# A change to a kernel

A Trainium2 kernel in raw Bass. Each change is traced through the code before it is run; then its result is given, and at the end why.

## The inputs

From the reference program:

~~~python
D_MODEL = 1024
BATCH = 1
SEQ = 2048
DEPTH = 1
MIX_WIDTH = D_MODEL
GLA_HEADS = 4
GLA_DV = (MIX_WIDTH // 2) // GLA_HEADS
GLA_DK = GLA_DV // 2
GLA_GATE_RANK = 16
GLA_GATE_NORM = 16.0
GLA_CHUNK = 16
RET_HEADS = 4
RET_DK = (MIX_WIDTH // 2) // RET_HEADS
RET_DV = RET_DK
RET_CHUNK = 128
ROPE_BASE = 10000.0
N_EXPERTS = 32
TOP_K = 4
D_EXPERT = D_MODEL
SWIGLU_LIMIT = 7.0
SWIGLU_ALPHA = 1.702
EPS = 1e-6
GLA_QK = GLA_HEADS * GLA_DK
GLA_VW = GLA_HEADS * GLA_DV
RET_QK = RET_HEADS * RET_DK
RET_VW = RET_HEADS * RET_DV
MIX_IN = 2 * GLA_QK + 2 * GLA_VW + GLA_GATE_RANK + 2 * RET_QK + 2 * RET_VW
kernel_name = 'hymba_gla_retnet_moe_adaln'
_drawn_inputs = setup_inputs
def setup_inputs(seed: int = 0) -> dict:
    key = jax.random.key(seed)
    ks = jax.random.split(key, 24)
    f32 = jnp.float32
    L, D, E, F = DEPTH, D_MODEL, N_EXPERTS, D_EXPERT
    nrm = lambda k, shape, fan: jax.random.normal(k, shape, f32) * (fan ** -0.5)
    x = jax.random.normal(ks[0], (BATCH, SEQ, D), f32)
    c = jax.random.normal(ks[1], (BATCH, D), f32)
    positions = (jnp.arange(SEQ, dtype=jnp.int32)[None, :]
                 + jax.random.randint(ks[2], (BATCH, 1), 0, 1024, dtype=jnp.int32))
    return {
        'x': x,
        'c': c,
        'positions': positions,
        'w_ada': nrm(ks[3], (L, D, 6 * D), D),
        'b_ada': 0.02 * jax.random.normal(ks[4], (L, 6 * D), f32),
        'norm1': 1.0 + 0.05 * jax.random.normal(ks[5], (L, D), f32),
        'w_in': nrm(ks[6], (L, D, MIX_IN), D),
        'w_gk2': nrm(ks[7], (L, GLA_GATE_RANK, GLA_QK), GLA_GATE_RANK),
        'b_gk': 0.1 * jax.random.normal(ks[8], (L, GLA_QK), f32),
        'gla_onorm': 1.0 + 0.05 * jax.random.normal(ks[9], (L, GLA_DV), f32),
        'ret_onorm': 1.0 + 0.05 * jax.random.normal(ks[10], (L, RET_DV), f32),
        'w_out': nrm(ks[11], (L, MIX_WIDTH, D), MIX_WIDTH),
        'norm2': 1.0 + 0.05 * jax.random.normal(ks[12], (L, D), f32),
        'w_router': nrm(ks[13], (L, D, E), D),
        'b_router': 0.01 * jax.random.normal(ks[14], (L, E), f32),
        'w_gu': nrm(ks[15], (L, E, D, 2 * F), D),
        'b_gu': 0.02 * jax.random.normal(ks[16], (L, E, 2 * F), f32),
        'w_down': nrm(ks[17], (L, E, F, D), F),
        'b_down': 0.02 * jax.random.normal(ks[18], (L, E, D), f32),
        'norm_f': 1.0 + 0.05 * jax.random.normal(ks[19], (D,), f32),
    }
def setup_inputs(seed=0):
    import zlib
    import numpy as np
    out = dict(_drawn_inputs(seed))
    spreads = {}
    factors = {'b_router': 2.673, 'b_gu': 6.905, 'b_down': 8.0}
    for name, (base, spread) in spreads.items():
        noise = np.random.default_rng([zlib.crc32(name.encode()), seed]).standard_normal(out[name].shape)
        drawn = base * np.exp(spread * noise) if base else spread * noise
        out[name] = __import__('jax').numpy.asarray(drawn.astype(out[name].dtype))
    for name, factor in factors.items():
        out[name] = (out[name] * factor).astype(out[name].dtype)
    return out
~~~

## The kernel

This version passes the check below. Parts that the changes do not touch are left out, as marked.

~~~python
from contextlib import ExitStack
import numpy as np
import concourse.bass as bass
from concourse import mybir
P = 128
F32 = mybir.dt.float32
F32R = mybir.dt.float32r
I32 = mybir.dt.int32
ALU = mybir.AluOpType
ACT = mybir.ActivationFunctionType
AX_X = mybir.AxisListType.X
D = 1024
S = 2048
NT = S // P
KD = D // P
N = 512
EPS = 1e-6
GH, GDK, GDV, RANK = 4, 64, 128, 16
RH, RDK = 4, 128
GATE_NORM = 16.0
SUB = 32
# ... lines 22 to 30 left out
HALF, HR = GT, P // 2
# ... lines 32 to 36 left out
PIECES = 4
SK = KD // PIECES
# ... lines 39 to 44 left out
class Kit:
    def __init__(self, nc, ctx, phase):
        self.nc, self.ctx, self.phase, self.signals = nc, ctx, phase, []
    def sb(self, name, shape, dt=F32):
        return self.ctx.enter_context(self.nc.sbuf_tensor(f"{self.phase}_{name}", shape, dt))
    def ps(self, name, shape):
        return self.ctx.enter_context(self.nc.psum_tensor(f"{self.phase}_bank_{name}", shape, F32))
# ... lines 52 to 54 left out
    def sems(self, names):
        return [self.sem(n) for n in names.split()]
# ... lines 57 to 59 left out
class Steps:
    def __init__(self, eng, sem, per_turn=0):
        self.eng, self.sem, self.per_turn, self.base, self.n = eng, sem, per_turn, 0, 0
    def turn(self, i):
        self.base, self.n = i * self.per_turn, 0
    def __call__(self, ins, wait=True):
        ins.then_inc(self.sem, 1)
# ... lines 67 to 75 left out
def for_tiles(eng, step):
    for u in range(2):
        step(u, u, 0)
    with eng.Fori(1, NT // 2 - 1) as j:
        for u in range(2):
            step(j * 2 + u, u, j)
    for u in range(2):
        step(NT - 2 + u, u, NT // 2 - 1)
# ... lines 84 to 94 left out
def expert_piece(A, expert, n):
    c, rows = n // PIECES, slice(n % PIECES * SK, (n % PIECES + 1) * SK)
    w, col = (A["w_gu"], (c % 2) * D + (c // 2) * N) if c < 4 else (A["w_down"], (c - 4) * N)
    return w.rearrange("o e (s p) n -> p (o e) s n", p=P)[:, bass.ds(expert, 1), rows, col:col + N]
def row(ap, n=P):
    return ap.rearrange("o n -> (o n)").partition_broadcast(n)
def constants():
# ... lines 102 to 105 left out
    parts["ones"] = np.ones((P, P))
# ... lines 107 to 115 left out
    half = RDK // 2
# ... lines 117 to 127 left out
        n += a.shape[1]
    return np.concatenate([np.asarray(a, np.float32) for a in parts.values()], axis=1), at
CONST_AT = constants()[1]
CONST_SHARED = CONST_AT["inv_freq"][0]
GAMMA_TILE = [float(np.exp(P * np.log(1.0 - 2.0 ** (-5.0 - h)))) for h in range(RH)]
def modulation_programs(nc, k, A, keep):
    FIRST, ORDER = 4, (0, 2, 1, 3)
    HK = KD // 2
    w = k.sb("w_ada", [P, FIRST, KD, N])
# ... lines 137 to 150 stand in the diff
        "silu_ready acc_full acc_read sum_step sum_ready ssq_done")
    ssq, rs = keep["ssq"], keep["rs"]
    root_done, x_half = keep["root_done"], keep["x_half"]
    w_in = [[k.sem(f"w_in{n}{half}") for half in range(2)] for n in range(FIRST)]
    w_dram = rows_of(A["w_ada"])
    ones, ident = keep["const"]("ones"), keep["const"]("ident")
    def sync(sp):
        sp.dma_start(c_row[:], A["c"].rearrange("o (s p) -> (o s) p", p=P)).then_inc(c_in, 16)
        sp.dma_start(keep["const_all"][:], A["const"][:, 0:CONST_SHARED]).then_inc(const_in, 16)
        for i in range(2):
            sp.dma_start(x[:, i], tiles_of(A["x"])[:, i:i + 1]).then_inc(keep["x_first"][i], 16)
        for n in ORDER:
            for half in range(2):
                rows = slice(half * HK, (half + 1) * HK)
                sp.dma_start(w[:, n, rows], w_dram[:, rows, n * N:(n + 1) * N]).then_inc(w_in[n][half], 16)
        col = w_in_column(0)
        for half, landed in enumerate(keep["raw_first"][0:2]):
            rows = slice(half * HK, (half + 1) * HK)
            sp.dma_start(keep["w_raw"][:, 0, rows], rows_of(A["w_in"])[:, rows, col:col + N]).then_inc(landed, 16)
# ... lines 170 to 184 stand in the diff
            nc.scalar.activation(squares[:], x[:, i], ACT.Square, accum_out=ssq[:, i:i + 1]).then_inc(ssq_done, 1)
            act.wait_ge(ssq_done, i + 1)
        nc.scalar.activation(rs[:], ssq[:], ACT.Sqrt, scale=1.0 / D, bias=keep["const"]("eps")).then_inc(root_done, 1)
    def vector(dve):
        step = Steps(dve, dve_step)
        dve.wait_ge(exp_done, 1)
        step(nc.vector.tensor_scalar(den[:], neg[:], 1.0, None, ALU.add))
        step(nc.vector.reciprocal(neg[:], den[:]))
        nc.vector.tensor_tensor(silu_row[:], c_row[:], neg[:], ALU.mult).then_inc(row_ready, 1)
        dve.wait_ge(row_turned, 1)
        step(nc.vector.tensor_copy(silu[:], turned[:, 0:KD]))
        for s in range(HK):
            nc.vector.tensor_scalar(silu_rep[:, s], ones, silu[:, s:s + 1], None, ALU.mult).then_inc(silu_ready, 1)
        rinv = keep["rinv"]
        def weighted_sum(j, n):
            dve.wait_ge(w_in[n][1], 16)
            if j:
                dve.wait_ge(acc_full, j)
            for s in range(HK, KD):
                if s == HK:
                    ins = nc.vector.tensor_scalar(total[:], w[:, n, s], silu[:, s:s + 1], None, ALU.mult)
                else:
                    dve.wait_ge(sum_step, j * (HK - 1) + s - HK)
                    ins = nc.vector.scalar_tensor_tensor(out=total[:], in0=w[:, n, s], scalar=silu[:, s:s + 1],
                                                         in1=total[:], op0=ALU.mult, op1=ALU.add)
# ... lines 210 to 224 stand in the diff
                                                in1=A1[:, cols], op0=ALU.mult, op1=ALU.mult))
            nc.vector.tensor_tensor(x[:, i, cols], x[:, i, cols], sh1[:, cols], ALU.add).then_inc(x_half[i][half], 1)
        for j, n in enumerate(ORDER):
            weighted_sum(j, n)
            evacuate(j, n)
            if j == 0:
                dve.wait_ge(root_done, 1)
                step(nc.vector.reciprocal(rinv[:], rs[:]))
            if n == 2:
                for i in range(2):
                    modulated(i, 0)
        modulated(0, 1)
        keep["last_half"] = lambda: modulated(1, 1)
    def tensor(pe):
# ... lines 239 to 251 stand in the diff
                keep["first_transposes"](0)
    return sync, scalar, vector, tensor
def projection_programs(nc, k, A, keep):
    HT = NT // 2
    CHUNKS, QUARTERS = 2 * NC_IN, 4
    QROWS = KD // QUARTERS
    raw = keep["w_raw"]
    hhi, hlo = (k.sb(n, [P, KD, HT, P], F32R) for n in ("h_hi", "h_lo"))
    MODS, PIECES = 4, 2
# ... lines 261 to 269 left out
    gap = max(0, keep["small_bytes"] - 4 * (2 * N * 2 + 2 * N + N + N + KD * RANK + KD * P))
# ... lines 271 to 280 left out
    HALF = RDK // 2
# ... lines 282 to 284 left out
    pos_ready, pos_turned, angle_step, angle_ready, sin_done = k.sems(
# ... lines 286 to 294 left out
    piece_used, mod_full, mod_b_in, mod_ready, mod_out = k.sems("piece_used mod_full mod_b_in mod_ready mod_out")
    post_step, post_done = k.sems("post_step post_done")
    C_SILU, C_Q, C_K, C_V = (C_GG // N, C_RG // N), C_RQ // N, C_RK // N, C_RV // N
    C_POST = (C_Q, C_K, C_V)
    tp = k.ps("tp", [P, 2, KD, P])
    acc = k.ps("acc", [P, 2, N])
    racc, mod_ps = k.ps("racc", [P, N]), k.ps("mod", [P, N])
    sq_done, dve_step, h_ready, t_done, hi_done, lo_done = k.sems(
        "sq_done dve_step h_ready t_done hi_done lo_done")
    whi_done, wlo_done, mm_done, acc_read, r_done, r_read, rank_in, rank_set, rhi_done, rlo_done = k.sems(
        "whi_done wlo_done mm_done acc_read r_done r_read rank_in rank_set rhi_done rlo_done")
# ... lines 306 to 310 left out
    def gpsimd(pool):
# ... lines 312 to 326 left out
        def load_mod(n):
            cols = slice((n + MODS) * N, (n + MODS + 1) * N)
            for s in range(KD):
                if n * KD + s >= PIECES:
                    pool.wait_ge(piece_used, n * KD + s - PIECES + 1)
                pool.dma_start(w_ada[:, s % PIECES], w_ada_t[:, s, cols]).then_inc(piece_in[s % PIECES], 16)
                if s == 3:
# ... lines 334 to 336 left out
                    pool.dma_start(mod[:], row(A["b_ada"][:, cols])).then_inc(mod_b_in, 16)
# ... lines 338 to 341 left out
        for half in range(2):
# ... lines 343 to 349 left out
            if half == 0:
# ... lines 351 to 354 left out
                pool.dma_start(keep["h2"][S:ROWS, :].rearrange("r (a n) -> r a n", n=P),
                               zeros.to_broadcast([P, D // P, P])).then_inc(keep["zero_out"], 16)
# ... lines 357 to 366 left out
    def scalar(act):
# ... lines 368 to 370 left out
        def split_hi(g):
# ... lines 372 to 377 left out
            for q in range(QUARTERS):
                rows = slice(q * QROWS, (q + 1) * QROWS)
                nc.scalar.copy(whi[:, g % 2, rows], raw[:, g % 2, rows]).then_inc(whi_done, 1)
        def square(half, i):
# ... lines 382 to 386 left out
            nc.scalar.activation(rs[:, i % 2:i % 2 + 1], ssq[:, i % 2:i % 2 + 1], ACT.Sqrt, scale=1.0 / D,
                                 bias=keep["const"]("eps")).then_inc(sq_done, 1)
        def h_hi(half, i):
# ... lines 390 to 392 left out
            for b in range(2):
                nc.scalar.copy(hhi[:, 4 * b:4 * b + 4, i], tp[:, i % 2, 4 * b:4 * b + 4]).then_inc(hi_done, 1)
        def evacuate(half, c, i):
            act.wait_ge(mm_done, (half * NC_IN + c) * HT + i + 2)
            act.wait_ge(out_done[i % 2], ((half * NC_IN + c) * (HT // 2) + i // 2 + 1) * 16)
            if c in (C_Q, C_K):
                scale = keep["xi_zeta"][:, 0:RH] if c == C_Q else keep["xi_zeta"][:, RH:2 * RH]
                for h in range(RH):
                    cols = slice(h * RDK, (h + 1) * RDK)
                    ins = nc.scalar.activation(stage[:, i % 2, cols], acc[:, i % 2, cols], ACT.Identity,
                                               scale=scale[:, h:h + 1])
                ins.then_inc(acc_read, 1)
            else:
                nc.scalar.activation(stage[:, i % 2], acc[:, i % 2],
                                     ACT.Silu if c in C_SILU else ACT.Identity).then_inc(acc_read, 1)
        def first_split(q):
            rows = slice(q * QROWS, (q + 1) * QROWS)
            if q % 2 == 0:
                act.wait_ge(keep["raw_first"][q // 2], 16)
            nc.scalar.copy(whi[:, 0, rows], raw[:, 0, rows]).then_inc(whi_done, 1)
        def first_h_hi(b):
            act.wait_ge(t_half if b == 0 else t_done, 1 if b == 0 else 3)
            nc.scalar.copy(hhi[:, 4 * b:4 * b + 4, 0], tp[:, 0, 4 * b:4 * b + 4]).then_inc(hi_done, 1)
# ... lines 416 to 422 left out
        for half in range(2):
            for c in range(NC_IN):
# ... lines 425 to 427 left out
                for i in range(HT):
# ... lines 429 to 439 left out
                    if c == 0 and i == 5:
                        act.wait_ge(rank_in, 16)
                        act.wait_ge(rank_set, 1)
                        nc.scalar.copy(rhi, rraw[:]).then_inc(rhi_done, 1)
# ... lines 444 to 447 left out
                for b in range(2 if c == 0 else 0):
                    act.wait_ge(r_done, half * 2 + b + 1)
                    act.wait_ge(glr_out, (half * 2 + b + 1) * 16)
                    nc.scalar.copy(glr_stage[:], racc[0:2 * RANK, :]).then_inc(r_read, 1)
    def sync(sp):
        with sp.Fori(0, 2) as half:
            for c in range(NC_IN):
                for i in range(HT):
                    if c in C_POST:
                        sp.wait_ge(post_done, (half * len(C_POST) + c - C_Q) * HT + i + 1)
                    else:
                        sp.wait_ge(acc_read, (half * NC_IN + c) * HT + i + 3)
# ... lines 460 to 467 left out
    def vector(dve):
        step = Steps(dve, dve_step)
        post = Steps(dve, post_step, HT * (2 * 6 + 2))
        def split_lo(g, quarters=range(QUARTERS)):
            if g >= 2:
                dve.wait_ge(mm_done, (g - 1) * HT + 1)
            for q in quarters:
                rows = slice(q * QROWS, (q + 1) * QROWS)
                dve.wait_ge(whi_done, g * QUARTERS + q + 1)
                nc.vector.tensor_tensor(wlo[:, g % 2, rows], raw[:, g % 2, rows], whi[:, g % 2, rows],
                                        ALU.subtract).then_inc(wlo_done, 1)
        def make_h(half, i):
            s = i % 2
            dve.wait_ge(sq_done, half * HT + i + 1)
            step(nc.vector.reciprocal(rinv[:, s:s + 1], rs[:, s:s + 1]))
            last = nc.vector.scalar_tensor_tensor(out=x[:, s], in0=x[:, s], scalar=rinv[:, s:s + 1],
                                                  in1=keep["A1"][:], op0=ALU.mult, op1=ALU.mult)
            step(last)
            nc.vector.tensor_tensor(x[:, s], x[:, s], keep["sh1"][:], ALU.add).then_inc(h_ready, 1)
# ... lines 487 to 529 left out
        for half in range(2):
# ... lines 531 to 541 left out
            def mod_piece(m, s):
                q = m * KD + s
                dve.wait_ge(piece_in[s % PIECES], ((half * MODS + m) * (KD // PIECES) + s // PIECES + 1) * 16)
                if s == 0:
                    ins = nc.vector.tensor_scalar(mod_sum[:], w_ada[:, 0], keep["silu"][:, 0:1], None, ALU.mult)
                else:
                    dve.wait_ge(piece_used, half * MODS * KD + q)
                    ins = nc.vector.scalar_tensor_tensor(out=mod_sum[:], in0=w_ada[:, s % PIECES],
                                                         scalar=keep["silu"][:, s:s + 1], in1=mod_sum[:],
                                                         op0=ALU.mult, op1=ALU.add)
                ins.then_inc(piece_used, 1)
# ... lines 553 to 556 left out
            def rotate(c, i):
# ... lines 558 to 561 left out
                dve.wait_ge(acc_read, (half * NC_IN + c) * HT + i + 3)
# ... lines 563 to 571 left out
            def center(c, i):
                st = stage[:, i % 2].rearrange("p (h d) -> p h d", h=RH)
                dve.wait_ge(acc_read, (half * NC_IN + c) * HT + i + 3)
# ... lines 575 to 607 left out
    def tensor_counts(pe):
        pe.sem_inc(mm_done, 1)
        pe.sem_inc(lo_done, 4)
        pe.sem_inc(acc_read, 2)
        pe.sem_inc(r_read, 1)
    def tensor(pe):
# ... lines 614 to 624 left out
        for half in range(2):
            for c in range(NC_IN):
# ... lines 627 to 629 left out
                for i in range(HT):
# ... lines 631 to 634 left out
                    pe.wait_ge(acc_read, (half * NC_IN + c) * HT + i + 1)
                    for s in range(KD):
# ... lines 637 to 644 left out
                        mm = split_product(nc, acc[:, i % 2], hhi[:, s, i], hlo[:, s, i], whi[:, g % 2, s],
# ... lines 646 to 653 left out
                    if i == 0 and c - 2 in range(MODS):
                        pe.wait_ge(piece_used, (half * MODS + c - 1) * KD)
                        pe.wait_ge(mod_ready, half * MODS + c - 1)
                        nc.tensor.matmul(mod_ps[:], keep["const"]("ones"), mod_sum[:], start=True,
# ... lines 658 to 663 left out
                        for h in (hhi, hlo):
                            mm = nc.tensor.matmul(racc[:], rank[:, s], h[:, s, t0:t0 + HT // 2],
                                                  start=(s == 0 and h is hhi), stop=(s == KD - 1 and h is hlo))
                    mm.then_inc(r_done, 1)
    return sync, gpsimd, scalar, vector, tensor, tensor_counts
def phase_entry(nc, k, A, keep):
    keep["root_done"], keep["mod_over"], keep["pos_in"] = k.sems("root_done mod_over pos_in")
    keep["raw_first"], keep["x_first"] = k.sems("raw_first0 raw_first1 raw_first2"), k.sems("x_first0 x_first1")
    keep["x_half"] = [[k.sem(f"x_half{i}{half}") for half in range(2)] for i in range(2)]
    with ExitStack() as ctx:
        km = Kit(nc, ctx, "mod")
        modulation = modulation_programs(nc, km, A, keep)
        keep["small_bytes"] = 4 * (4 * P + KD // 2 * P + 2 * D + D + N + D // 2)
    k.signals += km.signals
    projection = projection_programs(nc, k, A, keep)
    with nc.Block() as block:
        @block.sync
        def _(sp):
            modulation[0](sp)
            projection[0](sp)
        @block.gpsimd
        def _(pool):
            projection[1](pool)
        @block.scalar
        def _(act):
# ... lines 689 to 699 left out
def phase_mixer(nc, k, A, keep):
# ... lines 701 to 710 left out
    o_out = k.sb("o_out", [P, 2, D])
# ... lines 712 to 714 left out
    w_out_in, g1_in, w_gated, w_hi_done, w_lo_done = k.sems("w_out_in g1_in w_gated w_hi_done w_lo_done")
# ... lines 716 to 727 left out
    R = k.sb("ret_state", [P, RH, RDK])
    oc, sq = k.sb("oc", [P, 2, 8, GDV]), k.sb("sq", [P, 8, GDV])
    var, lnv, r8 = (k.sb(n, [P, 8]) for n in ("var", "lnv", "r8"))
    b_run, b_gT, b_q, b_k, b_gs, b_sc, b_go, b_ro = (k.ps(n, [P, N]) for n in "run gT q k gs sc go ro".split())
# ... lines 732 to 734 left out
    glr_in, glr_set, setup_dma, pool_set, wait_carrier = k.sems("glr_in glr_set setup_dma pool_set wait_carrier")
# ... lines 736 to 748 left out
    with nc.Block() as block:
        @block.sync
        def _(sp):
# ... lines 752 to 792 left out
            def step(i, u, j):
                if has(i, 1):
                    load_values(i + 1, 1 - u)
                if has(i, 2):
                    load_early(i + 2, u)
                if not is_tile(i, 0):
                    store(i - 1, 1 - u)
                if has(i, 1):
                    load_gates(i + 1, 1 - u)
            for_tiles(sp, step)
# ... lines 803 to 806 left out
        def _(pool):
# ... lines 808 to 828 left out
            def step(i, u, j):
                if has(i, 1):
                    k_up(i + 1, 1 - u, j + u)
                if has(i, 3):
                    low_rank(i + 3)
                gate_weights(u, j)
# ... lines 835 to 840 left out
            for_tiles(pool, step)
        @block.scalar
        def _(act):
            load_ln_exp(nc)
            def logs(t):
# ... lines 846 to 851 left out
                nc.scalar.activation(az_l[:], az_e[:], ACT.Ln, bias=const("ones")[:, 0:1]).then_inc(ev["ln"], 1)
            def sums(t):
# ... lines 854 to 856 left out
                nc.scalar.copy(bs[:], b_run[:]).then_inc(ev["bs"], 1)
# ... lines 858 to 866 left out
            def turned(t, u):
# ... lines 868 to 870 left out
                nc.scalar.copy(rqT[:, u], heads(b_q[:], RH))
                nc.scalar.copy(rkT[:, u], heads(b_k[:], RH)).then_inc(ev["rqT"], 1)
# ... lines 873 to 879 left out
            def gla_out(t, u):
# ... lines 881 to 883 left out
                nc.scalar.copy(oc[:, u, 0:GH], heads(b_go[:], GH)).then_inc(ev["og"], 1)
                act.wait_ge(ev["og"], t + 3)
                for h in range(GH):
                    ins = nc.scalar.activation(sq[:, h], oc[:, u, h], ACT.Square, accum_out=var[:, h:h + 1])
                ins.then_inc(ev["sqg"], 1)
            def ret_out(t, u):
# ... lines 890 to 892 left out
                nc.scalar.copy(oc[:, u, GH:2 * GH], heads(b_ro[:], RH))
                nc.scalar.activation(sq[:, GH:2 * GH], heads(b_ro[:], RH), ACT.Square).then_inc(ev["orr"], 1)
            def step(i, u, j):
                if has(i, 1):
                    exps(i + 1, 1 - u)
                if not is_tile(i, 0):
                    roots(i - 1)
                if has(i, 2):
                    logs(i + 2)
                gla_out(i, u)
                if has(i, 2):
                    sums(i + 2)
                ret_out(i, u)
                if has(i, 1):
                    turned(i + 1, 1 - u)
                act.wait_ge(w_gated, i + 1)
                at = bass.ds(j, 1)
                nc.scalar.activation(w_hi[:, u, at], w_out[:, u, at], ACT.Identity, scale=o_norm[:, u:u + 1]
                                     ).then_inc(w_hi_done, 1)
# ... lines 912 to 914 left out
            turned(0, 0)
            logs(1)
            sums(1)
            for_tiles(act, step)
            roots(NT - 1)
        @block.vector
        def _(dve):
# ... lines 922 to 930 left out
            def differences(t):
# ... lines 932 to 938 left out
                for c in range(NSUB):
                    ref = c * SUB + SUB // 2 - 1
                    ins = nc.vector.tensor_tensor(dk[:, :, kfrom[c]:kfrom[c] + kcols[c]], bp[:, :, 0:kcols[c]],
                                                  bp[:, :, ref:ref + 1].to_broadcast([P, PAIR, kcols[c]]), ALU.subtract)
                ins.then_inc(ev["d"], 1)
            def decayed(t, u):
# ... lines 945 to 954 left out
                for h in range(2):
                    rows = slice(h * GDK, (h + 1) * GDK)
                    nc.vector.scalar_tensor_tensor(out=qt[rows, :, :, h].rearrange("p a c t -> p (a c) t"),
                                                   in0=eq[rows], scalar=MOST_EXP,
                                                   in1=b_gT[rows, 0:2 * P].rearrange("p (c t) -> p c t", t=SUB),
# ... lines 960 to 963 left out
            def output(t, u, j):
# ... lines 965 to 967 left out
                for h in range(2 * GH):
                    gate = (GG if h < GH else RG - GH * GDV) + h * GDV
                    ins = nc.vector.scalar_tensor_tensor(out=o_out[:, u, h * GDV:(h + 1) * GDV], in0=oc[:, u, h],
                                                         scalar=r8[:, h:h + 1], in1=late[:, u, gate:gate + GDV],
                                                         op0=ALU.mult, op1=ALU.mult)
                ins.then_inc(ev["out"], 1)
            def step(i, u, j):
                now, last = i + 3, i + 2
                dve.wait_ge(ev["gs"], now)
                dve.wait_ge(ev["go"], last)
                for c in range(NSUB):
                    cols = slice(c * SUB, (c + 1) * SUB)
                    ins = nc.vector.tensor_tensor(
                        sg[0:kcols[c], :, cols], heads(b_gs[:], GH)[0:kcols[c], :, cols],
                        const("causal_scaled")[0:kcols[c], cols].unsqueeze(1).to_broadcast([kcols[c], GH, SUB]), ALU.mult)
                ins.then_inc(ev["sg"], 1)
                dve.wait_ge(ev["rs"], now)
                dve.wait_ge(ev["ro"], last)
                nc.vector.tensor_tensor(sr[:], heads(b_sc[:], RH), heads(const("decay"), RH), ALU.mult).then_inc(ev["sr"], 1)
                if has(i, 1):
                    decayed(i + 1, 1 - u)
                if has(i, 2):
                    log_decay(i + 2)
                if not is_tile(i, 0):
                    output(i - 1, 1 - u, j - 1 + u)
                dve.wait_ge(ev["gu"], now)
                dve.wait_ge(ev["go"], now)
                for h in range(GH):
                    pr, rows = h // 2, slice((h % 2) * GDK, (h % 2 + 1) * GDK)
                    cols = slice((h % 2) * GDV, (h % 2 + 1) * GDV)
                    ins = nc.vector.scalar_tensor_tensor(
                        out=St[rows, pr, cols], in0=St[rows, pr, cols], scalar=eb[rows, u, (pr + 1) * P - 1:(pr + 1) * P],
                        in1=b_gu[rows, pr * 2 * GDV + cols.start:pr * 2 * GDV + cols.stop], op0=ALU.mult, op1=ALU.add)
                ins.then_inc(ev["gS"], 1)
                dve.wait_ge(ev["ru"], now)
                dve.wait_ge(ev["ro"], now)
                for h in range(RH):
                    ins = nc.vector.scalar_tensor_tensor(out=R[:, h], in0=R[:, h], scalar=GAMMA_TILE[h],
                                                         in1=b_ru[:, h * RDK:(h + 1) * RDK], op0=ALU.mult, op1=ALU.add)
                ins.then_inc(ev["rR"], 1)
                if has(i, 2):
                    differences(i + 2)
                dve.wait_ge(ev["orr"], now)
                dve.wait_ge(ev["lnv"], last)
                nc.vector.tensor_reduce(var[:, GH:2 * GH], sq[:, GH:2 * GH], AX_X, ALU.add).then_inc(ev["red"], 1)
                if not is_tile(i, 0):
                    out_weights_lo(i - 1, 1 - u, j - 1 + u)
# ... lines 1015 to 1024 left out
            for_tiles(dve, step)
# ... lines 1026 to 1028 left out
        def _(pe):
# ... lines 1030 to 1056 left out
            def step(i, u, j):
# ... lines 1058 to 1078 left out
                for c in range(PAIR):
                    cols = slice(c * 2 * GDV, (c + 1) * 2 * GDV)
                    nc.tensor.matmul(b_go[:, cols], qe[:, u, c], St[:, c], start=True, stop=False, skip_group_check=True)
# ... lines 1082 to 1112 left out
            for_tiles(pe, step)
def routing_programs(nc, k, A, keep):
# ... lines 1115 to 1120 left out
    col, half = k.sb("col", [P, 8]), k.sb("half", [P, 2])
# ... lines 1122 to 1126 left out
    bd3 = k.sb("b_down_split", [3 * E, D], F32R)
    sh2, A2 = (k.sb(n, [P, D]) for n in ("sh2", "A2"))
    o, x = k.sb("o", [P, 2, D]), k.sb("x", [P, 2, D])
    ohi, olo = (k.sb(n, [P, 2, KD, P], F32R) for n in ("o_hi", "o_lo"))
    x2 = k.sb("x2", [P, 2, D])
    h2, yi = k.sb("h2", [P, D]), k.sb("yi", [P, 2, D])
# ... lines 1133 to 1139 left out
    best, top = k.sb("best", [P, 8]), k.sb("top", [P, 8])
# ... lines 1141 to 1144 left out
    sm, wt = k.ps("sm", [P, N]), k.ps("wt", [P, N])
    keep["fields"] = wt[0:1, 0:FIELDS * (NG + 2)]
    acc, tp, tq = k.ps("acc", [P, 2, N]), k.ps("tp", [P, KD, P]), k.ps("tq", [P, KD, P])
    names = ("x2a rkr t1 ohi olo mma mm x2 sq lnv rs h2 t2 h2t lg lgs ex W mask rk wt wtc bd yi rec stored").split()
    ev = {n: k.sem("ev_" + n) for n in names}
    setup_dma, pool_set, dve_step, h2_out, place_out, empty_set, empty_out = k.sems(
# ... lines 1151 to 1153 left out
    first_in, first_hi, first_lo, bd_gated, bd_hi, bd_lo = k.sems("first_in first_hi first_lo bd_gated bd_hi bd_lo")
    wait_carrier, table_ready, table_t = k.sems("wait_carrier table_ready table_t")
# ... lines 1156 to 1163 left out
    def sync(sp):
# ... lines 1165 to 1173 left out
        sp.dma_start(br[:], row(A["b_router"])).then_inc(setup_dma, 16)
# ... lines 1175 to 1178 left out
        sp.dma_start(norm2[:], row(A["norm2"])).then_inc(setup_dma, 16)
# ... lines 1180 to 1222 left out
    def scalar(act):
        act.sem_inc(h2_out, 16)
        load_ln_exp(nc)
        def first_weights_hi(n):
            act.wait_ge(first_in, RAW * 16)
            nc.scalar.copy(first[:, 0, n * SK:(n + 1) * SK], raw[:, n]).then_inc(first_hi, 1)
        def split_hi(t, u):
            act.wait_ge(ev["t1"], t + 3)
            act.wait_ge(ev["mm"], t + 1)
            for b in range(2):
                nc.scalar.copy(ohi[:, u, 4 * b:4 * b + 4], tp[:, 4 * b:4 * b + 4]).then_inc(ev["ohi"], 1)
        def weights_t(t):
            act.wait_ge(ev["wt"], t + 3)
            act.wait_ge(ev["bd"], t + 2)
            nc.scalar.copy(wT[:], wt[0:3 * E, 0:P]).then_inc(ev["wtc"], 1)
        def step(i, u, j):
            now, last = i + 3, i + 2
            act.wait_ge(ev["x2"], now)
            nc.scalar.activation(squares, x2[:, u], ACT.Square, accum_out=ssq[:]).then_inc(ev["sq"], 1)
            act.wait_ge(ev["sq"], now)
            nc.scalar.activation(lnv[:], ssq[:], ACT.Ln, scale=1.0 / D, bias=const("eps")).then_inc(ev["lnv"], 1)
            act.wait_ge(ev["lnv"], now)
            act.wait_ge(ev["h2"], last)
            nc.scalar.activation(rs[:], lnv[:], ACT.Exp, scale=-0.5).then_inc(ev["rs"], 1)
            if not (isinstance(i, int) and i >= NT - 2):
                split_hi(i + 2, u)
            if is_tile(i, NT - 1):
                for n in range(2):
                    first_weights_hi(n)
            act.wait_ge(ev["h2"], now)
            act.dma_start(h2_t[:, bass.ds(i, 1)], h2[:]).then_inc(h2_out, 16)
            act.wait_ge(ev["t2"], now)
            act.wait_ge(ev["lg"], last)
            for b in range(2):
                ins = nc.scalar.copy(h2T[:, 4 * b:4 * b + 4], tq[:, 4 * b:4 * b + 4])
            ins.then_inc(ev["h2t"], 1)
            if is_tile(i, NT - 1):
                for n in range(2, PIECES):
                    first_weights_hi(n)
            act.wait_ge(ev["lgs"], now)
            act.wait_ge(ev["W"], last)
            nc.scalar.activation(ex[:], lg[:], ACT.Exp, bias=neg[:]).then_inc(ev["ex"], 1)
            weights_t(i)
# ... lines 1266 to 1268 left out
        nc.scalar.copy(bd3[:], bd).then_inc(bd_hi, 1)
        for_tiles(act, step)
        act.wait_ge(h2_out, 16 * (NT + 1))
        act.sem_inc(rows_left, 1)
    def vector(dve):
# ... lines 1274 to 1286 left out
        def first_weights_lo(n):
            dve.wait_ge(first_hi, n + 1)
            rows = slice(n * SK, (n + 1) * SK)
            nc.vector.tensor_tensor(first[:, 1, rows], raw[:, n], first[:, 0, rows], ALU.subtract).then_inc(first_lo, 1)
# ... lines 1291 to 1295 left out
        def residual(t, u, j, c):
            dve.wait_ge(ev["mm" if c else "mma"], t + 3)
            dve.wait_ge(x_in[u], (j + 1) * 16)
            cols = slice(c * N, (c + 1) * N)
            nc.vector.tensor_tensor(x2[:, u, cols], acc[:, c], x[:, u, cols], ALU.add).then_inc(ev["x2" if c else "x2a"], 1)
# ... lines 1301 to 1327 left out
        def step(i, u, j):
            now, last = i + 3, i + 2
            own.base, own.n = SETUP + (0 if is_tile(i, 0) else i * PER - BEFORE), 0
            residual(i, u, j, 1)
            if not is_tile(i, 0):
                first_rows(i - 1, 1 - u, j - 1 + u)
            dve.wait_ge(ev["rs"], now)
            dve.wait_ge(ev["t2"], last)
            dve.wait_ge(h2_out, (i + 1) * 16)
            own(nc.vector.scalar_tensor_tensor(out=h2[:], in0=x2[:, u], scalar=rs[:], in1=A2[:], op0=ALU.mult,
                                               op1=ALU.mult))
            nc.vector.tensor_tensor(h2[:], h2[:], sh2[:], ALU.add).then_inc(ev["h2"], 1)
            if not (isinstance(i, int) and i >= NT - 2):
                split_lo(i + 2, u)
            if not is_tile(i, NT - 1):
                residual(i + 1, 1 - u, j + u, 0)
            if not is_tile(i, 0):
                list_places(i - 1, 1 - u)
            if is_tile(i, NT - 1):
                for n in range(2):
                    first_weights_lo(n)
            dve.wait_ge(ev["lg"], now)
            own(nc.vector.tensor_tensor(lg[:], sm[:, 0:E], br[:], ALU.add))
            dve.sem_inc(wait_carrier, 1)
            own(nc.vector.max(best[:], lg[:]))
            nc.vector.tensor_scalar(neg[:], best[:, 0:1], -1.0, None, ALU.mult).then_inc(ev["lgs"], 1)
            own(nc.vector.memset(best[:, TOPK:8], NOWHERE))
            dve.sem_inc(wait_carrier, 1)
            own(nc.vector.match_replace(lr[:], best[:], lg[:], -NOWHERE))
            nc.vector.tensor_tensor(mask[:], lr[:], lg[:], ALU.not_equal).then_inc(ev["mask"], 1)
            dve.wait_ge(ev["mask"], now)
            dve.wait_ge(ev["ex"], now)
            dve.wait_ge(ev["wt"], last)
            own(nc.vector.tensor_tensor(W[:], ex[:], mask[:], ALU.mult))
            own(nc.vector.tensor_reduce(den[:], W[:], AX_X, ALU.add))
            own(nc.vector.reciprocal(den[:], den[:]))
            own(nc.vector.tensor_scalar(W[:], W[:], den[:], None, ALU.mult))
            own(nc.vector.tensor_copy(W3[:, 0:2], W[:].unsqueeze(1).to_broadcast([P, 2, E])))
            nc.vector.tensor_tensor(W3[:, 2], W[:], W3[:, 0], ALU.subtract).then_inc(ev["W"], 1)
            assert own.n == PER - (BEFORE if is_tile(i, 0) else 0), own.n
# ... lines 1368 to 1371 left out
        for_tiles(dve, step)
        own.base, own.n = SETUP + NT * PER - BEFORE, 0
# ... lines 1374 to 1391 left out
        for i, turned in enumerate((gT, tT, hT)):
            fin(nc.vector.tensor_copy(turned[:], wt[0:E, i * P:(i + 1) * P]))
        dve.sem_inc(table_ready, 1)
        dve.wait_ge(table_t, 2)
        for i, sums in enumerate((cumg, cumt, cumh)):
# ... lines 1397 to 1434 left out
    def tensor(pe):
# ... lines 1436 to 1442 left out
        def product(t, u, c, s0=0, s1=KD):
# ... lines 1444 to 1446 left out
            for s in range(s0, s1):
                at = c * GH + s % GH
                mm = split_product(nc, acc[:, c], ohi[:, u, s], olo[:, u, s], w_hi[:, s // GH, at], w_lo[:, s // GH, at],
# ... lines 1450 to 1452 left out
        def step(i, u, j):
            now, last = i + 3, i + 2
            more = not is_tile(i, NT - 1)
            if more:
                product(i + 1, 1 - u, 0, 0, 2)
            if not (isinstance(i, int) and i >= NT - 2):
                transposed(i + 2, u, j + 1)
            if more:
                product(i + 1, 1 - u, 0, 2, KD)
            pe.wait_ge(ev["h2"], now)
            pe.wait_ge(ev["h2t"], last)
            pe.wait_ge(ev["yi"], last)
            for s in range(KD):
                mm = nc.tensor.transpose(tq[:, s], h2[:, s * P:(s + 1) * P], ident)
            mm.then_inc(ev["t2"], 1)
            if more:
                product(i + 1, 1 - u, 1, 0, 2)
            pe.wait_ge(ev["h2t"], now)
            pe.wait_ge(ev["lgs"], last)
            pe.wait_ge(ev["rkr"], last)
            for s in range(KD):
                mm = nc.tensor.matmul(sm[:, 0:E], h2T[:, s], wr[:, s], start=(s == 0), stop=(s == KD - 1))
            mm.then_inc(ev["lg"], 1)
            if more:
                product(i + 1, 1 - u, 1, 2, KD - 1)
            pe.wait_ge(ev["mask"], now)
            nc.tensor.matmul(sm[:, E:2 * E], const("before"), mask[:], start=True, stop=True)
            nc.tensor.matmul(sm[:, 2 * E:3 * E], const("ones"), mask[:], start=True, stop=True).then_inc(ev["rk"], 1)
            pe.wait_ge(ev["W"], now)
            pe.wait_ge(ev["wtc"], last)
            nc.tensor.transpose(wt[0:3 * E, 0:P], W3[:].bitcast(F32).rearrange("p a e -> p (a e)"), ident
                                ).then_inc(ev["wt"], 1)
            if more:
                product(i + 1, 1 - u, 1, KD - 1, KD)
            pe.wait_ge(ev["wtc"], now)
            for c in range(2):
                mm = nc.tensor.matmul(tq[:, 4 * c:4 * c + 4].rearrange("p s n -> p (s n)"), wT[:],
                                      bd3[:, c * N:(c + 1) * N], start=True, stop=True)
            mm.then_inc(ev["bd"], 1)
            if is_tile(i, NT - 1):
                pe.sem_inc(rows_left, 1)
# ... lines 1494 to 1507 left out
        nc.tensor.matmul(sm[:, E:2 * E], tT[:], const("before")[0:E, 0:E], start=True, stop=True)
        nc.tensor.matmul(sm[:, 2 * E:3 * E], hT[:], const("before")[0:E, 0:E], start=True, stop=True).then_inc(table_t, 1)
# ... lines 1510 to 1515 left out
def expert_programs(nc, k, A, keep):
    const = keep["const"]
    NCH, NGU = 6, 4
# ... lines 1519 to 1523 left out
    xs = k.sb("rows", [P, SLOTS, D])
# ... lines 1525 to 1533 left out
    acc = k.ps("acc", [P, 5, N])
    tx = k.ps("tx", [P, 2, 4, P])
    ta = k.ps("ta", [P, 4, P])
    (word_set, rec_in, g2_in, g2_set, bias_in, hi_done, lo_done, mm_done, read_done, sg_done, act_done,
     ta_done, ahi_done, alo_done, tx_done, xhi_done, xlo_done, rows_in, y_out0, y_out1, clip_step, wait_carrier,
     sg_set, word_step, next_set, token_set, share_set, rest_in, pad_set, half_step) = k.sems(
# ... lines 1540 to 1552 left out
    def bank(c, t):
# ... lines 1554 to 1566 left out
    def place_in(w, after=0):
# ... lines 1568 to 1624 left out
    def gpsimd(pool):
# ... lines 1626 to 1628 left out
        def fetch_tile(t, rows=P):
# ... lines 1630 to 1647 left out
        for half in range(2):
# ... lines 1649 to 1659 left out
        with pool.Fori(0, NG) as g:
            with pool.If(count > g):
# ... lines 1662 to 1688 left out
                for c in (NGU, NGU + 1):
                    for t in range(SLOTS):
                        with pool.If(G.has(t)):
                            rows = HR if t == HALF else P
# ... lines 1693 to 1698 left out
    def scalar(act):
# ... lines 1700 to 1706 left out
        def weights_hi(g, n, freed):
# ... lines 1708 to 1710 left out
            nc.scalar.copy(whi[c % 2][:, j * SK:(j + 1) * SK], raw[:, n % RAW]).then_inc(hi_done, 1)
        def rows_hi(turn, t):
            act.wait_ge(tx_done, turn + 2)
            n = HR if t == HALF else P
            for b in range(2):
                nc.scalar.copy(xhi[:, t, 4 * b:4 * b + 4, 0:n], tx[:, b, :, 0:n]).then_inc(xhi_done, 1)
# ... lines 1717 to 1723 left out
        with act.Fori(0, NG) as g:
            with act.If(count > g):
                G = Group(act, g)
                nT = G.nT
                def activations_hi(q, t):
                    act.wait_ge(ta_done, G.pair_tile(q, t))
                    n = HR if t == HALF else P
                    nc.scalar.copy(ahi[:, t, 4 * q:4 * q + 4, 0:n], ta[:, :, 0:n]).then_inc(ahi_done, 1)
# ... lines 1732 to 1778 left out
    def vector(dve):
# ... lines 1780 to 1793 left out
        def weights_lo(g, n):
            dve.wait_ge(hi_done, g * (PIECES * NCH) + n + 1)
            c, j = n // PIECES, n % PIECES
            rows = slice(j * SK, (j + 1) * SK)
# ... lines 1798 to 1806 left out
        def join(G, c):
            dve.wait_ge(mm_done, G.chunk_tile(c, HALF))
            lo = acc[HR:P, bank(c, HALF)]
            if c < NGU:
                ins = nc.vector.tensor_tensor(half_lo[:], lo, bias[HR:P, column(c):column(c) + N], ALU.add)
            else:
                ins = nc.vector.tensor_copy(half_lo[:], lo)
            ins.then_inc(half_step, 1)
            dve.wait_ge(half_step, G.halves * 8 + (c + 1 if c < NGU else 2 * c - 3))
        def gate_bias(G, g, q, t):
            c = 2 * q
            if t == HALF:
# ... lines 1819 to 1824 left out
                nc.vector.tensor_tensor(half_gu[:], acc[0:HR, bank(c, t)], half_lo[:], ALU.add).then_inc(read_done, 1)
# ... lines 1826 to 1874 left out
        with dve.Fori(0, NG) as g:
            with dve.If(count > g):
# ... lines 1877 to 1884 left out
                def weigh(c, t):
                    cols = slice((c - NGU) * N, (c - NGU + 1) * N)
                    if t == HALF:
                        join(G, c)
                        nc.vector.tensor_tensor(half_lo[:], acc[0:HR, bank(c, t)], half_lo[:], ALU.add).then_inc(half_step, 1)
                        dve.wait_ge(half_step, G.halves * 8 + 2 * (c - 1))
                        nc.vector.scalar_tensor_tensor(out=weighted_at(c, t), in0=half_lo[:], scalar=share[0:HR, t:t + 1],
                                                       in1=g2[0:HR, cols], op0=ALU.mult, op1=ALU.mult).then_inc(read_done, 1)
# ... lines 1893 to 1900 left out
                    nc.vector.scalar_tensor_tensor(
                        out=weighted_at(c, t), in0=acc[:, bank(c, t)],
                        scalar=share[:, t:t + 1],
                        in1=g2[:, cols], op0=ALU.mult, op1=ALU.mult).then_inc(read_done, 1)
# ... lines 1905 to 1945 left out
    def tensor(pe):
        ident = const("ident")
        def rows(t):
# ... lines 1949 to 2033 left out
def finish_programs(nc, k, A, keep):
# ... lines 2035 to 2041 left out
    nf_in, sq_done, rms_done, inv_done, done, out_done, warmed = k.sems(
# ... lines 2043 to 2049 left out
        for half in range(2):
# ... lines 2051 to 2080 left out
def phase_tokens(nc, k, A, keep):
    keep["rows_left"], keep["table_step"] = k.sems("rows_left table_step")
# ... lines 2083 to 2118 left out
        keep = {"mods": dram("mods", (P, 4, D))}
# ... lines 2120 to 2136 left out
                keep["A1"], keep["sh1"] = ke.sb("A1", [P, D]), ke.sb("sh1", [P, D])
# ... lines 2138 to 2163 left out
    A = {n: nc.dram_tensor("in_" + n, a.shape, mybir.dt.from_np(a.dtype), kind="ExternalInput").ap()
         for n, a in arrays.items()}
# ... lines 2166 to 2169 left out
~~~

## The check

Each version is built for the chip and then run in the instruction-level simulator with its race detector on. The run must end, and the outputs must be finite and agree with the reference within bounds. A version can fail by a data race, a semaphore race, a deadlock, NaN or inf, wrong values, a read of memory that it has not written, or a refusal by the build. The simulator fills memory that was never written with NaN and refuses most reads of bytes that still belong to an earlier tile. The race detector takes semaphore waits and drains, with what follows from them, as order. Queue order serves between TensorE's matmuls and transposes, except in the row-tile case below; on another engine it does not order a compute instruction's write after an earlier compute instruction's read, whatever the distance. It also counts as data races, when nothing orders them, two engines on one PSUM bank and 32-partition quadrant, reads included; two matmuls from different row tiles of one tiling mode into one bank and quadrant; and two Pool instructions in which different Q7 cores both read or both write the same 16 partitions, the cores being counted from each operand's start partition. A wait on an engine's compute instruction covers its earlier compute instructions. Most reads of SBUF or PSUM bytes last written under another tensor's name are refused, padding included.

## Change 1, to the kernel above

~~~diff
--- before.py
+++ after.py
@@ -137,14 +137,16 @@
     c_row, neg, den, silu_row = (k.sb(n, [KD, P]) for n in ("c_row", "exp_neg_c", "den", "silu_row"))
     silu = keep["silu"]
     silu_rep = k.sb("silu_rep", [P, HK, P])
-    b = k.sb("b_ada", [P, 2 * D])
+    rows, ROW = k.sb("rows", [P // 2, 2 * D]), 32
+    b, norm1_row = rows[0:1], rows[ROW:ROW + 1, 0:D]
     norm1 = k.sb("norm1", [P, D])
     total = k.sb("w_sum", [P, N])
     squares = k.sb("squares", [P, D], mybir.dt.bfloat16)
     x, A1, sh1 = keep["x"], keep["A1"], keep["sh1"]
     k.ps("below", [P, 4, N])
     acc = k.ps("acc", [P, 2, N])
-    turned = k.ps("turned", [P, N])
+    turned, spread = k.ps("turned", [P, N]), k.ps("spread", [P, N])
+    row_in, spread_done, norm1_set = k.sems("row_in spread_done norm1_set")
     c_in, b_in, const_in, exp_done, dve_step, row_ready, row_turned = k.sems(
         "c_in b_in const_in exp_done dve_step row_ready row_turned")
     silu_ready, acc_full, acc_read, sum_step, sum_ready, ssq_done = k.sems(
@@ -170,15 +172,18 @@
         col = w_in_column(1)
         sp.dma_start(keep["w_raw"][:, 1], rows_of(A["w_in"])[:, :, col:col + N]).then_inc(keep["raw_first"][2], 16)
     def scalar(act):
+        act.dma_start(norm1_row, A["norm1"][0:1, :]).then_inc(row_in, 16)
+        act.dma_start(b, A["b_ada"][:, 0:2 * D]).then_inc(b_in, 16)
         act.wait_ge(c_in, 16)
         nc.scalar.activation(neg[:], c_row[:], ACT.Exp, scale=-1.0).then_inc(exp_done, 1)
-        act.dma_start(b[:], row(A["b_ada"][:, 0:2 * D])).then_inc(b_in, 16)
-        act.dma_start(norm1[:], row(A["norm1"])).then_inc(b_in, 16)
         act.dma_start(keep["pos_i"], A["positions"].rearrange("o (t p) -> (o t) p", p=P)).then_inc(keep["pos_in"], 16)
         at, width = CONST_AT["inv_freq"]
         act.dma_start(keep["inv_freq"][:], A["const"][:, at:at + width]).then_inc(keep["pos_in"], 16)
         at = CONST_AT["xi"][0]
         act.dma_start(keep["xi_zeta"][:], A["const"][:, at:at + 2 * RH]).then_inc(keep["pos_in"], 16)
+        for half, bank in enumerate((spread, turned)):
+            act.wait_ge(spread_done, half + 1)
+            nc.scalar.copy(norm1[:, half * N:(half + 1) * N], bank[:]).then_inc(norm1_set, 1)
         act.wait_ge(const_in, 16)
         for i in range(2):
             act.wait_ge(keep["x_first"][i], 16)
@@ -210,15 +215,15 @@
                 ins.then_inc(sum_ready if s == KD - 1 else sum_step, 1)
         def evacuate(j, n):
             dve.wait_ge(acc_full, j + 1)
-            if j == 0:
-                dve.wait_ge(b_in, 32)
             cols = slice((n % 2) * N, (n % 2 + 1) * N)
-            out = sh1 if n < 2 else A1
-            nc.vector.tensor_tensor(out[:, cols], acc[:, j % 2], b[:, n * N:(n + 1) * N], ALU.add).then_inc(acc_read, 1)
-            if n >= 2:
-                dve.wait_ge(acc_read, j + 1)
-                step(nc.vector.scalar_tensor_tensor(out=A1[:, cols], in0=A1[:, cols], scalar=1.0, in1=norm1[:, cols],
-                                                    op0=ALU.add, op1=ALU.mult))
+            if n < 2:
+                ins = nc.vector.tensor_copy(sh1[:, cols], acc[:, j % 2])
+            else:
+                dve.wait_ge(norm1_set, 2)
+                ins = nc.vector.scalar_tensor_tensor(out=A1[:, cols], in0=acc[:, j % 2], scalar=1.0, in1=norm1[:, cols],
+                                                     op0=ALU.add, op1=ALU.mult)
+            ins.then_inc(acc_read, 1)
+            dve.wait_ge(acc_read, j + 1)
         def modulated(i, half):
             cols = slice(half * N, (half + 1) * N)
             step(nc.vector.scalar_tensor_tensor(out=x[:, i, cols], in0=x[:, i, cols], scalar=rinv[:, i:i + 1],
@@ -239,13 +244,18 @@
         pe.wait_ge(const_in, 16)
         pe.wait_ge(row_ready, 1)
         nc.tensor.transpose(turned[:, 0:KD], silu_row[:], ident[0:KD, 0:KD]).then_inc(row_turned, 1)
+        pe.wait_ge(row_in, 16)
+        nc.tensor.matmul(spread[:], ones[ROW:ROW + 1, :], norm1_row[:, 0:N], start=True, stop=True).then_inc(spread_done, 1)
         pe.wait_ge(silu_ready, HK)
+        nc.tensor.matmul(turned[:], ones[ROW:ROW + 1, :], norm1_row[:, N:D], start=True, stop=True).then_inc(spread_done, 1)
+        pe.wait_ge(b_in, 16)
         for j, n in enumerate(ORDER):
             if j >= 2:
                 pe.wait_ge(acc_read, j - 1)
+            nc.tensor.matmul(acc[:, j % 2], ones[0:1, :], b[:, n * N:(n + 1) * N], start=True, stop=False)
             pe.wait_ge(w_in[n][0], 16)
             for s in range(HK):
-                nc.tensor.matmul(acc[:, j % 2], silu_rep[:, s], w[:, n, s], start=(s == 0), stop=False)
+                nc.tensor.matmul(acc[:, j % 2], silu_rep[:, s], w[:, n, s], start=False, stop=False)
             pe.wait_ge(sum_ready, j + 1)
             nc.tensor.matmul(acc[:, j % 2], ones, total[:], start=False, stop=True).then_inc(acc_full, 1)
             if n == 1:
~~~

### Trace

1. Hunks in order.
 - Allocation: `b_ada` [128, 2048] becomes `rows` [64, 2048], with views `b` (partition 0) and `norm1_row` (partition 32). `norm1` stays. Bank `spread` and semaphores `row_in`, `spread_done` and `norm1_set` are new.
 - `scalar`: two one-row DMAs move to the head; two broadcast DMAs go; two copies from `spread` and `turned` fill `norm1`.
 - `evacuate`: the `b_in` 32 wait and the add of `b` go; one op per chunk remains, then a wait on `acc_read`.
 - `tensor`: two K=1 matmuls spread norm1, one K=1 matmul opens each `acc` group with the bias, and the `silu_rep` matmuls become `start=False`.

2. Space. `rows` takes 2*D floats per partition, as `b_ada` did, so `4 * (4 * P + KD // 2 * P + 2 * D + D + N + D // 2)` still describes the region. PSUM: `below` 4 banks, `acc` 2, `turned` 1, `spread` 1, total 8 of 8. It fits exactly. The Trainium skill's PSUM page gives 8 banks of 2 KiB. Three more semaphores are taken; `Kit.sem` is left out, so no total can be formed.

3. Operands. `act.dma_start(norm1_row, A["norm1"][0:1, :])` moves [1, 1024] to [1, 1024]; `b` takes [1, 2048] from `A["b_ada"][:, 0:2 * D]`. For the spread, lhsT is `ones[32:33, :]` [1, 128], rhs is `norm1_row[:, 0:N]` [1, 512], both at partition 32, out [128, 512], one bank. For the bias, lhsT is `ones[0:1, :]` and rhs `b[:, n * N:(n + 1) * N]`, both at partition 0. The Trainium skill's TensorE page wants row positions at 0/32/64/96 that match the operands' start, which holds. Only one partition is contracted, so the unwritten partitions of `rows` are not read. The name `rows` is rebound inside `sync` as a local; the views `b` and `norm1_row` were taken before and are unaffected.

4. Who writes before each read? `ones`: `pe.wait_ge(const_in, 16)` at the head of PE. `norm1_row`: `row_in` 16, one DMA. `b`: `b_in` 16, one DMA now, so 16 is its whole count; the old wait for 32 is removed with its second DMA. `norm1`: two ACT copies raise `norm1_set` to 2, and DVE waits for 2 before the `n >= 2` op. All closed.

5. Do different row tiles meet in one bank? The transpose into `turned[:, 0:KD]` contracts 8 partitions from 0, so row tile 0 of the 32-row mode. The second spread matmul writes all of `turned` from row tile 32. Queue order does not serve there. The intervening line is `pe.wait_ge(silu_ready, HK)`, with HK = 4. The four increments come from DVE after `dve.wait_ge(row_turned, 1)`, and `row_turned` is raised by the transpose. So the order is transpose, row_turned, DVE, silu_ready, matmul. The DVE read of `turned` precedes the same increments (`step(nc.vector.tensor_copy(silu[:], turned[:, 0:KD]))`), so neither the overwrite nor the bank meeting is unordered. The first spread matmul, issued before that wait, goes to `spread`, a bank nobody else has used.

6. ACT reads. `act.wait_ge(spread_done, 1)` then the copy of `spread` into columns 0..511; `spread_done` 2, then `turned` into 512..1023. Both increments are on PE, in order. DVE's earlier read of the `turned` bank is ordered before ACT's through `silu_ready` and `spread_done`. These banks (6 and 7 by allocation order) become `racc` and `mod` later. ACT's copies reach `norm1_set` 2, DVE's chunk j=1 waits for that, `acc_read` 2 follows, and PE waits for `acc_read` 2 at j=3. Hence later PE writes there are ordered.

7. The accumulation group, by hand.
 - j=0, n=0: bias with start=True into `acc[:, 0]`, clearing the bank's bits and writing 128 x 512; four `silu_rep` matmuls and one `total` matmul add; `acc_full` 1.
 - j=1, n=2: the same in `acc[:, 1]`.
 - j=2, n=1: `acc_read` 1 is waited for before the bias matmul, and it is raised by DVE's read of bank 0.
 - j=3, n=3: `acc_read` 2, bias slice 1536..2047, inside 2048.
 Could the bias (row tile 0, 32-row mode) and the full-array matmuls form a row-tile conflict? They differ in tiling mode and both contain rows 0 to 31; the conflict named by the check is different row tiles of one mode. Queue order serves here.

8. Values. Before: `acc + b`, then for scale chunks `(A1 + 1) * norm1`. After: `acc` already holds the bias; `(acc + 1) * norm1[:, cols]` for n = 2, 3 and a copy for n = 0, 1. `cols` is 0..511 for n=2 and 512..1023 for n=3, matching the halves of `norm1`. DVE takes one PSUM input and one SBUF input, which is legal; the output is fp32.

9. Order on DVE. Each chunk has one `acc_read` increment, four in all, as before. `dve.wait_ge(acc_read, j + 1)` now follows every chunk, so `modulated` reads finished A1 and sh1: after n=2, half 0 of A1 (j=1) and of sh1 (j=0); after j=3, the second halves. Removed `step` calls lower the count on `dve_step`, but `Steps` keeps its own count from zero, and no printed line waits for a fixed number of it in this phase.

10. Is there a cycle? ACT waits for `spread_done` before the squares and `root_done`. PE needs for it `const_in`, `row_ready` (DVE after `exp_done`, issued earlier on ACT), `row_in` and `silu_ready`. None needs a later ACT instruction. DVE waits for `root_done` after chunk 0; ACT reaches it once the x DMAs land. PE's `b_in` wait needs only a DMA issued first on ACT. No cycle.

11. Reuse of the region by projection buffers. `rows` is now read last by PE's bias matmul of j=3, before `acc_full` 4, which DVE awaits before its last evacuation; previously DVE itself read `b` then. So a writer ordered after that evacuation is ordered after the new read. `norm1` is still last read by DVE at j=3, covered by `acc_read` 4. Some of the waits of the projection writers themselves are in lines left out.

12. Weighing. The riskiest new access is the row-tile-32 matmul into `turned` after the row-tile-0 transpose; `pe.wait_ge(silu_ready, HK)` closes it. Bias, norm and group flags agree with the earlier arithmetic. What remains is the unseen semaphore total and the builder's handling of one-partition fp32 matmuls, neither of which a printed line makes a fault. The version is expected to pass.

Verdict before the run: it passes the check (chance of passing: 86 in 100).

### Result

The version passed the check. It also gave the right result on a Trainium2 chip.

## Why change 1 passed

A near version was refused by the build:

~~~text
AssertionError: ran out of SBUF while allocating tensor ent_w_lo (dt.float32r[128, 2, 8, 512]); need 32768B, have 29664B (base=199680, top=229344)
  line 687, in phase_entry: projection = projection_programs(nc, k, A, keep)
  line 282, in projection_programs: whi, wlo = (k.sb(n, [P, 2, KD, N], F32R) for n in ("w_hi", "w_lo"))
  line 282, in <genexpr>: whi, wlo = (k.sb(n, [P, 2, KD, N], F32R) for n in ("w_hi", "w_lo"))
  line 49, in sb: return self.ctx.enter_context(self.nc.sbuf_tensor(f"{self.phase}_{name}", shape, dt))
~~~

From that version to this one:

~~~diff
--- before.py
+++ after.py
@@ -138,6 +138,7 @@
     silu = keep["silu"]
     silu_rep = k.sb("silu_rep", [P, HK, P])
-    b = k.sb("b_ada", [1, 2 * D])
-    norm1, norm1_row = k.sb("norm1", [P, D]), k.sb("norm1_row", [1, D])
+    rows, ROW = k.sb("rows", [P // 2, 2 * D]), 32
+    b, norm1_row = rows[0:1], rows[ROW:ROW + 1, 0:D]
+    norm1 = k.sb("norm1", [P, D])
     total = k.sb("w_sum", [P, N])
     squares = k.sb("squares", [P, D], mybir.dt.bfloat16)
@@ -172,6 +173,6 @@
         sp.dma_start(keep["w_raw"][:, 1], rows_of(A["w_in"])[:, :, col:col + N]).then_inc(keep["raw_first"][2], 16)
     def scalar(act):
-        act.dma_start(norm1_row[:], A["norm1"][0:1, :]).then_inc(row_in, 16)
-        act.dma_start(b[:], A["b_ada"][:, 0:2 * D]).then_inc(b_in, 16)
+        act.dma_start(norm1_row, A["norm1"][0:1, :]).then_inc(row_in, 16)
+        act.dma_start(b, A["b_ada"][:, 0:2 * D]).then_inc(b_in, 16)
         act.wait_ge(c_in, 16)
         nc.scalar.activation(neg[:], c_row[:], ACT.Exp, scale=-1.0).then_inc(exp_done, 1)
@@ -245,7 +246,7 @@
         nc.tensor.transpose(turned[:, 0:KD], silu_row[:], ident[0:KD, 0:KD]).then_inc(row_turned, 1)
         pe.wait_ge(row_in, 16)
-        nc.tensor.matmul(spread[:], ones[0:1, :], norm1_row[:, 0:N], start=True, stop=True).then_inc(spread_done, 1)
+        nc.tensor.matmul(spread[:], ones[ROW:ROW + 1, :], norm1_row[:, 0:N], start=True, stop=True).then_inc(spread_done, 1)
         pe.wait_ge(silu_ready, HK)
-        nc.tensor.matmul(turned[:], ones[0:1, :], norm1_row[:, N:D], start=True, stop=True).then_inc(spread_done, 1)
+        nc.tensor.matmul(turned[:], ones[ROW:ROW + 1, :], norm1_row[:, N:D], start=True, stop=True).then_inc(spread_done, 1)
         pe.wait_ge(b_in, 16)
         for j, n in enumerate(ORDER):
@@ -683,5 +684,5 @@
         km = Kit(nc, ctx, "mod")
         modulation = modulation_programs(nc, km, A, keep)
-        keep["small_bytes"] = 4 * (4 * P + KD // 2 * P + 2 * D + 2 * D + N + D // 2)
+        keep["small_bytes"] = 4 * (4 * P + KD // 2 * P + 2 * D + D + N + D // 2)
     k.signals += km.signals
     projection = projection_programs(nc, k, A, keep)
~~~

The change adds a one-row home for `norm1`, and the limit that the near version broke is SBUF. A one-row tensor still reserves its bytes on all 128 partitions, and the message reports the shortage that followed.

The near version had `b` at `[1, 2 * D]` and a separate `norm1_row` at `[1, D]`, so its `small_bytes`, the phase's tensors without `w_ada`, was `4 * (4 * P + KD // 2 * P + 2 * D + 2 * D + N + D // 2)` = 24576 bytes. The line `gap = max(0, keep["small_bytes"] - ...)` subtracts 4 * 5248 = 20992, giving a gap of 3584. The build needed 32768 bytes for `w_lo` and had 29664, short by 3104.

Here `rows, ROW = k.sb("rows", [P // 2, 2 * D]), 32` puts both rows in the bytes `b_ada` already had. `small_bytes` is 20480, as in the passing kernel, so the gap is 0 and `w_lo` fits, likely with 3584 - 3104 = 480 bytes spare (how the gap is spent is not printed).

The packing places `norm1_row` at partition 32, so the second spread matmul uses another row tile than the transpose into `turned`. `pe.wait_ge(silu_ready, HK)` orders them through `row_turned` and DVE. What happens without that wait is not run.

The trace in hindsight. Step 2 decided it: `rows` costs what `b_ada` did and `small_bytes` is unchanged. It stopped short of the gap, which the near version shows to be 3584 there and 0 here. Step 5 rightly closes the row-tile risk in `turned`.

One false detail, step 10: "a DMA issued first on ACT". The load of `b` is second, behind that of `norm1_row`; both still precede every ACT wait, so no cycle follows.

Steps 2 and 12 left the semaphore total open, and step 12 the builder's view of one-partition fp32 matmuls; step 11 left some of the projection writers' waits to unprinted lines. The pass settles these for the build and the simulated run, and the chip run gave the right result.

To carry over. When a change adds a one-partition SBUF tensor to a nearly full phase, count its free-dimension bytes as taken on every partition and follow them into any later size formula. If rows are packed at another partition to save space, check that matmuls from the new row tile are ordered by a wait or an explicit drain against those from other row tiles of the same tiling mode in the same bank and quadrant.
